# A change to a kernel

A Trainium2 kernel in raw Bass. Each change is traced through the code before it is run; then its result is given, and at the end why.

## The inputs

From the reference program:

~~~python
D_MODEL = 1024
BATCH = 1
SEQ = 256
DEPTH = 1
N_MEM = 256
MIX_WIDTH = D_MODEL
ML_HEADS = 4
ML_WIDTH = MIX_WIDTH // 2
ML_HEAD_DIM = ML_WIDTH // ML_HEADS
ML_CHUNK = 64
ML_CONV = 4
SWA_HEAD_DIM = 64
SWA_WIDTH = MIX_WIDTH - ML_WIDTH
SWA_HEADS = SWA_WIDTH // SWA_HEAD_DIM
SWA_KV_HEADS = SWA_HEADS // 4
SWA_GROUP = SWA_HEADS // SWA_KV_HEADS
SWA_KV_WIDTH = SWA_KV_HEADS * SWA_HEAD_DIM
WINDOW = 128
BLOCK = 128
REL_BUCKETS = 32
REL_MAX_DIST = 128
XA_HEADS = 4
XA_HEAD_DIM = D_MODEL // XA_HEADS
D_FF = 256 * ((8 * D_MODEL // 3 + 255) // 256)
FFN_CONV = 3
ALPHA = (2.0 * DEPTH) ** 0.25
BETA = (8.0 * DEPTH) ** -0.25
EPS = 1e-5
IN_SPLITS = (2 * ML_WIDTH, 3 * ML_WIDTH, 4 * ML_WIDTH, 4 * ML_WIDTH + ML_HEADS, 4 * ML_WIDTH + 2 * ML_HEADS, 4 * ML_WIDTH + 2 * ML_HEADS + SWA_WIDTH, 4 * ML_WIDTH + 2 * ML_HEADS + SWA_WIDTH + SWA_KV_WIDTH)
N_IN = IN_SPLITS[-1] + SWA_KV_WIDTH
f32 = jnp.float32
SC_WIDTH = D_MODEL // 4
SC_GROUPS = 4
SC_KERNEL = 3
def setup_inputs(seed=0):
    out = dict(first_inputs(seed))
    for name, value in second_inputs(seed + 1).items():
        if name != "x":
            out[name + "_2"] = value
    return out
def setup_inputs(seed=0):
    import zlib
    import numpy as np
    out = dict(_drawn_inputs(seed))
    spreads = {}
    factors = {'ml_conv_b': 8.0,
     'ml_i_bias': 42.468,
     'ml_norm_g': 4.99,
     'swa_sinks': 8.0,
     'ffn_conv_b': 5.156,
     'ssm_conv_b_2': 8.0,
     'ssm_d_2': 4.127,
     'ssm_norm_w_2': 5.217}
    for name, (base, spread) in spreads.items():
        noise = np.random.default_rng([zlib.crc32(name.encode()), seed]).standard_normal(out[name].shape)
        drawn = base * np.exp(spread * noise) if base else spread * noise
        out[name] = __import__('jax').numpy.asarray(drawn.astype(out[name].dtype))
    for name, factor in factors.items():
        out[name] = (out[name] * factor).astype(out[name].dtype)
    return out
~~~

## The kernel

This version passes the check below. Parts that the changes do not touch are left out, as marked.

~~~python
from contextlib import ExitStack
import numpy as np
import concourse.bass as bass
from concourse import mybir
F32 = mybir.dt.float32
F32R = mybir.dt.float32r
ALU = mybir.AluOpType
ACT = mybir.ActivationFunctionType
AX = mybir.AxisListType.X
T = 256
ALPHA = 2.0 ** 0.25
LN_EPS = 1e-5
RMS_EPS = 1e-6
BIG = 1e30
HALF = 4
NRAW = 6
NHL = 4
AHEAD = 2
VEC = {}
def _vec_layout():
    at = 0
    for name, n in (("ml_conv_w", 32), ("ml_conv_b", 8), ("ml_norm_g", 4), ("ln1_g", 8), ("ln1_b", 8),
                    ("ln2_g", 8), ("ln2_b", 8), ("ln3_g", 8), ("ln3_b", 8), ("ffn_conv_w", 132),
                    ("ffn_conv_b", 44), ("c", 8), ("mod_b", 48), ("g_pre_mix", 8), ("g_post_mix", 8),
                    ("g_pre_ffn", 8), ("g_post_ffn", 8), ("sc_conv_w", 6), ("ssm_conv_w", 24),
                    ("ssm_conv_b", 6), ("ssm_norm_w", 4), ("ssm_d", 4), ("sinks", 8), ("w_if", 64),
                    ("w_dt", 64), ("ib", 1), ("fb", 1), ("dtb", 1), ("alog", 1), ("rel", 8)):
        VEC[name] = at
        at += n
    return at
NV = _vec_layout()
CON = {"ident": 0, "mneg": 128, "mstrict": 256, "tri": 384, "ones": 512, "o1024": 640, "o128": 768,
       "o256": 896}
NC_ = 1024
class Queue:
    def __init__(self, sem):
        self.sem, self.n, self.todo, self.seen = sem, 0, [], {}
    def wait(self, *tokens):
        need = {}
        for t in tokens:
            if t is not None:
                k = id(t[0])
                if t[1] > self.seen.get(k, 0) and t[1] > need.get(k, (None, 0))[1]:
                    need[k] = t
        for k, (sem, v) in need.items():
            self.seen[k] = v
            self.todo.append(lambda e, s=sem, v=v: e.wait_ge(s, v))
    def do(self, fn, *tokens, inc=True):
        self.wait(*tokens)
        if not inc:
            self.todo.append(fn)
            return None
        self.n += 1
        self.todo.append(lambda e: fn(e).then_inc(self.sem, 1))
        return (self.sem, self.n)
    def now(self):
        return (self.sem, self.n)
class Bank:
    def __init__(self, ap):
        self.ap, self.free = ap, []
class Banks:
    def __init__(self, banks):
        self.banks, self.i = banks, 0
    def get(self):
        b = self.banks[self.i % len(self.banks)]
        self.i += 1
        return b
def build(nc, A, out):
    with ExitStack() as ctx:
        def sb(name, cols, dt=F32):
            return ctx.enter_context(nc.sbuf_tensor(name, [128, cols], dt))
        def sem(name):
            return ctx.enter_context(nc.semaphore(name))
        PE, AC, DV, SP, GP = (Queue(sem(n)) for n in ("s_pe", "s_act", "s_dve", "s_sp", "s_pool"))
        con = sb("con", NC_)
        vec = sb("vec", NV)
        raw = sb("raw", NRAW * 1024)
        hir = sb("hir", NHL * 1024, F32R)
        lor = sb("lor", NHL * 1024, F32R)
        X = sb("X", 2048)[:, :].rearrange("p (k t) -> p k t", t=T)
        INH = sb("INH", 2048, F32R)[:, :].rearrange("p (k t) -> p k t", t=T)
        INL = sb("INL", 2048, F32R)[:, :].rearrange("p (k t) -> p k t", t=T)
        HIH = sb("HIH", 22 * T, F32R)[:, :].rearrange("p (k t) -> p k t", t=T)
        HIL = sb("HIL", 22 * T, F32R)[:, :].rearrange("p (k t) -> p k t", t=T)
        SQ = sb("SQ", 1024)[:, :].rearrange("p (a n) -> p a n", a=2)
        st = sb("st", 4 * T)[:, :].rearrange("p (a t) -> p a t", t=T)
        FA_N = 58 * 256
        FA = sb("FA", FA_N)
        SMALL = sb("small", 448)
        MACC = sb("macc", 2048)
        bk = [Bank(ctx.enter_context(nc.psum_tensor(f"ps{i}", [128, 512], F32))[:, :]) for i in range(8)]
        lin, att = Banks(bk[0:3]), Banks(bk[3:8])
        ROWS = [SQ[:, i // 2, (i % 2) * T:(i % 2 + 1) * T] for i in range(4)] + [st[:, i, :] for i in range(3)]
        at = [0]
        def fa(blocks):
            v = FA[:, at[0] * 256:(at[0] + blocks) * 256]
            at[0] += blocks
            assert at[0] * 256 <= FA_N, at[0]
            return v
        def fat(blocks):
            return fa(blocks).rearrange("p (k t) -> p k t", t=T)
        def C(name, n=128, p=128):
            return con[0:p, CON[name]:CON[name] + n]
        def V(name, i=0, n=1, p=128):
            return vec[0:p, VEC[name] + i:VEC[name] + i + n]
        def act(o, i, f, *w, **kw):
            return AC.do(lambda e: e.activation(o, i, f, **kw), *w)
        def tt(o, a, b, op, *w):
            return DV.do(lambda e: e.tensor_tensor(o, a, b, op), *w)
        def ts(o, a, s1, s2, op0, op1, *w):
            if op1 is None:
                return DV.do(lambda e: e.tensor_scalar(o, a, s1, None, op0), *w)
            return DV.do(lambda e: e.tensor_scalar(o, a, s1, s2, op0, op1), *w)
        def stt(o, a, s, b, op0, op1, *w):
            return DV.do(lambda e: e.scalar_tensor_tensor(out=o, in0=a, scalar=s, in1=b, op0=op0, op1=op1), *w)
        def copy(o, i, *w):
            return DV.do(lambda e: e.tensor_copy(o, i), *w)
        def recip(o, i, *w):
            return DV.do(lambda e: e.reciprocal(o, i), *w)
        def rstd(o, v, eps, *w):
            t = ts(o, v, eps, None, ALU.add, None, *w)
            return t, recip(o, o, act(o, o, ACT.Sqrt, t))
        def mm(o, l, r, *w, start=True, stop=True, inc=False):
            return PE.do(lambda e: e.matmul(o, l, r, start=start, stop=stop, skip_group_check=True), *w, inc=inc)
        def tr(o, i, ident, *w, inc=False):
            return PE.do(lambda e: e.transpose(o, i, ident), *w, inc=inc)
        nsem = [0]
        def dma(o, i, *w, s=None, q=None):
            if s is None:
                nsem[0] += 1
                s = sem(f"s_d{nsem[0]}")
            q = q or SP
            q.wait(*w)
            q.todo.append(lambda e: e.dma_start(o, i).then_inc(s, 16))
            return (s, 16)
        t_con = dma(con[:, :], A["consts"])
        t_vec = dma(vec[:, :], A["vecs"])
        t_x = dma(X, A["xT"].rearrange("(k p) t -> p k t", p=128))
        plan = []
        mods = [(g, k) for g in range(6) for k in range(8)]
        def add_mod(n):
            for _ in range(n):
                if mods:
                    g, k = mods.pop(0)
                    plan.append((("mod", g, k), A["mod_w_2"][k * 128:(k + 1) * 128, g * 1024:(g + 1) * 1024], 0, None))
        def plain(w, c0, k0, n):
            return [(slice(0, 128), slice(0, n), slice(0, 256),
                     w[k0 * 128:(k0 + n) * 128, c0:c0 + 256].rearrange("(k p) c -> p k c", p=128))]
        def add(key, w, c0, kt, mod=0):
            for k0 in range(0, kt, HALF):
                n = min(HALF, kt - k0)
                plan.append(((key, k0), plain(w, c0, k0, n), n, True))
            add_mod(mod)
        def add2(key, w, c0, key1, w1, c1, kt=8, mod=0):
            for k0 in range(0, kt, HALF):
                plan.append(((key, k0), plain(w, c0, k0, HALF), HALF, True))
                plan.append(((key1, k0), plain(w1, c1, k0, HALF), HALF, True))
            add_mod(mod)
        w_in, w_out, w2 = A["w_in"], A["w_out"], A["w_in_2"]
# ... lines 160 to 164 left out
        for c in range(2):
            for k0 in (0, 4):
                parts = [(slice(0, 128), slice(0, 4), slice(128 * g, 128 * g + 128),
                          w_in[k0 * 128:(k0 + 4) * 128, 2056 + 256 * g + 128 * c:2056 + 256 * g + 128 * c + 128]
                          .rearrange("(k p) c -> p k c", p=128)) for g in range(2)]
                plan.append(((("sq", c), k0), parts, 4, "pairs"))
            add_mod(2)
        for c in range(2):
            add(("o", c), w_in, 1536 + 256 * c, 8, mod=2)
        for k0 in (0, 4):
            plan.append(((("mem", 0), k0), [(slice(0, 128), slice(0, 4), slice(0, 256),
                         A["memT"][k0 * 128:(k0 + 4) * 128, :].rearrange("(k p) t -> p k t", p=128))], 4, False))
        for c in range(8):
            add(("kv", c), A["xa_wkv"], 256 * c, 8, mod=1)
        for c in range(4):
            plan.append(((("wout", c), 0), plain(w_out, 256 * c, 0, 4), 4, True))
            parts = [(slice(64 * g, 64 * g + 64), slice(0, 4), slice(0, 256),
                      w_out[512 + 256 * g:768 + 256 * g, 256 * c:256 * c + 256]
                      .rearrange("(j p) c -> p j c", p=64)) for g in range(2)]
            plan.append(((("wout", c), 4), parts, 4, True))
            add_mod(2)
        add2(("xq", 0), A["xa_wq"], 0, ("xq", 1), A["xa_wq"], 256, mod=2)
# ... lines 187 to 198 left out
        P2 = {"scb": 0, "scc": 256, "scx": 512, "q": 768, "k": 1024, "v": 1280, "z0": 1536, "z1": 1792,
              "xs0": 2048, "xs1": 2304, "bc": 2560}
        assert not mods, mods
        add2(("q", 2), w2, P2["q"], ("k", 2), w2, P2["k"])
        for n in ("v", "xs0", "xs1", "bc", "scc", "scx", "scb", "z0", "z1"):
            add((n, 2), w2, P2[n], 8)
        for c in range(8):
            add(("gl", c), w2, 2824 + 256 * c, 8)
        for c in range(4):
            add(("gl", 8 + c), w2, 2824 + 2048 + 256 * c, 8)
            add(("ya", c), A["w_sc_out"], 256 * c, 2)
            add(("yb", c), A["w_sb_out"], 256 * c, 2)
            add(("yc", c), A["w_ssm_out"], 256 * c, 4)
        for c in range(4):
            add(("wo", c), A["w_o"], 256 * c, 8)
        for c in range(11):
            if c == 0:
                add2(("fi", 0), A["w_ffn_in"], 0, ("fi", 11), A["w_ffn_in"], 2816)
                continue
            add(("fi", c), A["w_ffn_in"], 256 * c, 8)
            add(("fi", 11 + c), A["w_ffn_in"], 2816 + 256 * c, 8)
        for c in range(4):
            add(("fo", c), A["w_ffn_out"], 256 * c, 22)
        rsem = [sem(f"s_r{i}") for i in range(NRAW)]
        rval = [0] * NRAW
        rfree = [[] for _ in range(NRAW)]
        hfree = [[] for _ in range(NHL)]
        where = {}
        loaded = [0]
        staged = [0]
        used = [0]
        nhl = [0]
        def rawv(s):
            return raw[:, s * 1024:(s + 1) * 1024].rearrange("p (k c) -> p k c", c=256)
        def hlv(tile, s):
            return tile[:, s * 1024:(s + 1) * 1024].rearrange("p (k c) -> p k c", c=256)
        MOD = SMALL[:, 168:424]
        SC = MOD[:, 64:72]
        GM = MOD[:, 72:104]
        t_sc = act(SC, V("c", n=8), ACT.Silu, t_vec)
        mfree = [[], []]
        t_md = []
        def mod_step(g, k, w, t):
            acc = MACC[:, (g % 2) * 1024:(g % 2) * 1024 + 1024]
            if k == 0:
                t = ts(acc, w, SC[:, 0:1], None, ALU.mult, None, t, t_sc, *mfree[g % 2])
            else:
                t = stt(acc, w, SC[:, k:k + 1], acc, ALU.mult, ALU.add, t, DV.now())
            if k == 7:
                b = att.get()
                PE.wait(t, t_con, *b.free)
                for j in range(8):
                    tm = mm(b.ap[:, j:j + 1], acc[:, j * 128:(j + 1) * 128], con[:, CON["ones"]:CON["ones"] + 1], inc=j == 7)
                mfree[g % 2] = [tm]
                tmd = tt(MOD[:, 8 * g:8 * g + 8], b.ap[:, 0:8], V("mod_b", 8 * g, 8), ALU.add, tm, t_vec)
                b.free = [tmd]
                t_md.append(tmd)
            return t
        def load():
            i = loaded[0]
            loaded[0] += 1
            s = i % NRAW
            if plan[i][3] is None:
                rval[s] += 16
                dma(raw[:, s * 1024:(s + 1) * 1024], plan[i][1], *rfree[s], s=rsem[s])
            for ps, ks, cs, src in plan[i][1] if plan[i][3] is not None else ():
                rval[s] += 16
                dma(rawv(s)[ps, ks, cs], src, *rfree[s], s=rsem[s])
            where[i] = (s, (rsem[s], rval[s]))
        def stage():
            i = staged[0]
            if i >= len(plan):
                return
            while loaded[0] <= min(i, len(plan) - 1):
                load()
            staged[0] += 1
            key, _, n, kind = plan[i]
            s, t = where[i]
            if kind is None:
                rfree[s] = [mod_step(key[1], key[2], raw[:, s * 1024:(s + 1) * 1024], t)]
                return
            src = rawv(s)[:, 0:n, :]
            if kind:
                h = nhl[0] % NHL
                nhl[0] += 1
                hi, lo, fr = hlv(hir, h)[:, 0:n, :], hlv(lor, h)[:, 0:n, :], hfree[h]
            else:
                h = None
                hi, lo, fr = HIH[:, key[1]:key[1] + n, :], HIL[:, key[1]:key[1] + n, :], []
            if kind == "pairs":
                for j in range(2):
                    sv = src.rearrange("p k (g j d) -> p k g j d", g=2, j=2)[:, :, :, j, :]
                    hv, lv = (x[:, :, 128 * j:128 * j + 128].rearrange("p k (g d) -> p k g d", g=2) for x in (hi, lo))
                    a = act(hv, sv, ACT.Copy, t, *fr)
                    b = tt(lv, sv, hv.bitcast(F32), ALU.subtract, t, a, *fr)
            else:
                a = act(hi, src, ACT.Copy, t, *fr)
                b = tt(lo, src, hi.bitcast(F32), ALU.subtract, t, a, *fr)
            rfree[s] = [a, b]
            where[i] = (h, a, b)
        def take(key, k0):
            while plan[used[0]][3] is None:
                used[0] += 1
            i = used[0]
            assert plan[i][0] == (key, k0), (plan[i][0], key, k0)
            used[0] += 1
            while staged[0] <= i:
                stage()
            n = sum(1 for p in plan[i + 1:staged[0]] if p[3] is not None)
            while n < AHEAD and staged[0] < len(plan):
                n += plan[staged[0]][3] is not None
                stage()
            return i
        def weights(key, k0):
            i = take(key, k0)
            h, a, b = where[i]
            return h, hlv(hir, h), hlv(lor, h), a, b
        class Inp:
            def __init__(self, hi, lo):
                self.hi, self.lo, self.tok, self.free = hi, lo, {}, []
            def put(self, k, n, src, *w):
                a = act(self.hi[:, k:k + n, :], src, ACT.Copy, *w, *self.free)
                b = tt(self.lo[:, k:k + n, :], src, self.hi[:, k:k + n, :].bitcast(F32), ALU.subtract,
                       a, *w, *self.free)
                for j in range(k, k + n):
                    self.tok[j] = (a, b)
                return b
        def three(o, lh, ll, rh, rl, start, stop):
            mm(o, lh, rh, start=start, stop=False)
            mm(o, lh, rl, start=False, stop=False)
            return PE.do(lambda e: e.matmul(o, ll, rh, start=False, stop=stop, skip_group_check=True), inc=stop)
        def linears(keys, kt, x, outs=None):
            bs = [lin.get() for _ in keys]
            default = lambda p: [(p[:, 0:256], "f", lambda w, k: w[:, k, 0:128]),
                                 (p[:, 256:512], "f", lambda w, k: w[:, k, 128:256])]
            oo = [(outs or default)(b.ap) for b in bs]
            first = [True] * len(keys)
            done = [None] * len(keys)
            for b in bs:
                PE.wait(*b.free)
            for k0 in range(0, kt, HALF):
                n = min(HALF, kt - k0)
                ws = []
                for key in keys:
                    ws.append(weights(key, k0))
                for k in range(n):
                    kk = k0 + k
                    last = kk == kt - 1
                    for c, (h, hi, lo, ta, tb) in enumerate(ws):
                        PE.wait(ta, tb, *x.tok[kk])
                        for o, kind, *rest in oo[c]:
                            if kind == "f":
                                cv = rest[0]
                                done[c] = three(o, cv(hi, k), cv(lo, k), x.hi[:, kk, :], x.lo[:, kk, :], first[c], last)
                            else:
                                tk = slice(rest[0] * 128, rest[0] * 128 + 128)
                                cv = rest[1]
                                done[c] = three(o, x.hi[:, kk, tk], x.lo[:, kk, tk], cv(hi, k), cv(lo, k), first[c], last)
                            first[c] = False
                        if k == n - 1:
                            if not last:
                                fn = PE.todo.pop()
                                hfree[h] = [PE.do(fn)]
                            else:
                                hfree[h] = [done[c]]
            return list(zip(bs, done))
        def linear(key, kt, x, outs=None):
            return linears([key], kt, x, outs)[0]
        def wide2(ap):
            return ap.rearrange("p (b t) -> p b t", t=T)
        ts_x = [(t_x,)] * 8
        xin = Inp(INH, INL)
        for k in range(0, 8, 4):
            xin.put(k, 4, X[:, k:k + 4, :], t_x)
        def conv2(o, ps, K, wname, bname, nb, i, *w):
            wv = lambda j, b: V(wname, j * nb + i + b)
            t = [None, None]
            for b in range(2):
                p = ps[:, b * T:(b + 1) * T]
                t[b] = act(o[:, b, :], p, ACT.Identity, *w, scale=wv(K - 1, b), bias=V(bname, i + b))
            t = [t[1], t[1]]
            for s in range(1, K):
                for b in range(2):
                    p = ps[:, b * T:(b + 1) * T]
                    t[b] = stt(o[:, b, s:T], p[:, 0:T - s], wv(K - 1 - s, b), o[:, b, s:T],
                               ALU.mult, ALU.add, t[b])
            return t
        KC = fat(8)
        VC = fa(8).rearrange("p (m c) -> p m c", m=2)
        base = at[0]
        QK = fat(8)
        VM = fa(4).rearrange("p (m c) -> p m c", m=2)
        OG = fat(4)
        SQT = fat(4)
        SKV = fat(2)
        SVT = SKV[:, 1, :].rearrange("p (m c) -> p m c", m=2)
        BI = fat(8)
        tmp0 = at[0]
        UC = SMALL[:, 0:8].rearrange("p (m h) -> p m h", m=2)
        g = lin.get()
        PE.wait(t_vec, t_x)
        for n in range(2):
            for k in range(8):
                tg = mm(g.ap[0:4, n * T:(n + 1) * T], vec[:, VEC["w_if"] + 8 * k + 4 * n:VEC["w_if"] + 8 * k + 4 * n + 4],
                        X[:, k, :], start=k == 0, stop=k == 7, inc=(n == 1 and k == 7))
        ig, fg, ab, ex, lf, Fc, U = (v[0:4, :] for v in ROWS)
        t1 = ts(ig, g.ap[0:4, 0:T], V("ib", p=4), None, ALU.add, None, tg, t_vec)
        t2 = ts(fg, g.ap[0:4, T:2 * T], V("fb", p=4), None, ALU.add, None)
        g.free = [t2]
# ... lines 408 to 417 left out
        def bias_table():
# ... lines 419 to 426 left out
            scr = nc.dram_tensor("toeplitz", [8, 128, 384], F32)
# ... lines 428 to 430 left out
            for h in range(8):
                src = bass.AP(tensor=sv.tensor, offset=h * 128 * 384 + 127, ap=[[383, 128], [1, 256]])
                ts_.append(dma(BI[:, h, :], src, t, q=GP))
            return ts_
        t_bi = bias_table()
# ... lines 436 to 451 left out
        b.free = [t_skv]
# ... lines 453 to 461 left out
        mix.free = [PE.now()]
# ... lines 463 to 468 left out
        def mem_kv():
            for c in range(4):
                b, t = linear(("kv", c), 8, mem)
                b.free = [act(KC[:, 2 * c:2 * c + 2, :], wide2(b.ap), ACT.Copy, t)]
                t_kc.append(b.free[0])
                yield
            for c in range(4):
                b, t = linear(("kv", 4 + c), 8, mem, lambda p: [
                    (p[:, 256 * m:256 * m + 256], "t", m, lambda w, k: w[:, k, :]) for m in range(2)])
                b.free = [act(VC[:, :, 256 * c:256 * c + 256], wide2(b.ap), ACT.Copy, t)]
                t_kc.append(b.free[0])
                yield
        at[0] = tmp0
        AR = fa(3).rearrange("p (h n) -> p h n", h=2)
        WW = fa(3).rearrange("p (h n) -> p h n", h=2)
        EM = fat(2)
        HH = fat(2)
        DN = fat(2)
        ml_end = at[0]
        def mlstm():
            b = att.get()
            PE.wait(t9, t_con, *b.free)
            for m in range(2):
                t = tr(b.ap[:, 4 * m:4 * m + 4], U[:, m * 128:m * 128 + 128], con[0:4, 0:4], inc=(m == 1))
            t_uc = copy(UC, b.ap[:, 0:8].rearrange("p (m h) -> p m h", m=2), t)
            b.free = [t_uc]
            fr = [*t_bi]
            for hp in range(2):
                h0 = 2 * hp
                bm, bf = att.get(), att.get()
                PE.wait(*bm.free, t10)
                for h in range(2):
                    tm = mm(bm.ap[:, h * T:(h + 1) * T], con[0:4, h0 + h:h0 + h + 1].to_broadcast([4, 128]), Mx, inc=h == 1)
                PE.wait(*bf.free, t_fm)
                for h in range(2):
                    tf = mm(bf.ap[:, h * T:(h + 1) * T], con[0:4, h0 + h:h0 + h + 1].to_broadcast([4, 128]), FM, inc=h == 1)
                m3 = wide2(bm.ap)
                mn = C("mneg").unsqueeze(1).to_broadcast([128, 2, 128])
                a1 = tt(AR[:, :, 0:128], m3[:, :, 0:128], mn, ALU.add, tm, *fr)
                a2 = tt(AR[:, :, 256:384], m3[:, :, 128:256], mn, ALU.add)
                a3 = copy(AR[:, :, 128:256], m3[:, :, 128:256])
                bm.free = [a3]
                t_em = act(EM, wide2(bf.ap), ACT.Exp, tf, *fr, scale=-1.0)
                bf.free = [t_em]
                tw = None
                for h in range(2):
                    act(WW[:, h, 0:256], AR[:, h, 0:256], ACT.Exp, a3, t_uc, *fr, scale=-1.0, bias=UC[:, 0, h0 + h:h0 + h + 1])
                    tw = act(WW[:, h, 256:384], AR[:, h, 256:384], ACT.Exp, scale=-1.0, bias=UC[:, 1, h0 + h:h0 + h + 1])
                yield
# ... lines 518 to 536 left out
                for h in range(2):
                    cs = slice((h0 + h) * 128, (h0 + h + 1) * 128)
                    mm(n3[:, h, :], VM[:, 0, cs], WW[:, h, 0:256], start=True, stop=False)
                    tn = mm(n3[:, h, 128:256], VM[:, 1, cs], WW[:, h, 256:384], start=False, stop=True, inc=h == 1)
                t = act(DN, d3, ACT.Abs, td, *fr)
                bd.free = [t]
                t = tt(DN, DN, EM, ALU.max, t, t_em)
# ... lines 544 to 551 left out
                bu.free = [tc]
                tq = act(DN, HH, ACT.Square, tc)
                yield
                bv = att.get()
                t = mm(bv.ap, C("o128"), DN.rearrange("p h t -> p (h t)"), tq, *bv.free, inc=True)
                t0, t = rstd(DN, wide2(bv.ap), LN_EPS, t)
                bv.free = [t0]
# ... lines 559 to 561 left out
                tp = mix.put(h0, 2, OG[:, h0:h0 + 2, :], to)
                fr = [tp, PE.now()]
                yield
        def swa():
            at[0] = tmp0
            LG = fa(6).rearrange("p (j n) -> p j n", j=4)
            PT = fa(6).rearrange("p (x j q) -> p x j q", x=3, j=4)
            SM = SMALL[:, 8:40]
            mx, nm, rs, es = (SM[:, 8 * i:8 * i + 8].rearrange("p (n j) -> p n j", n=2) for i in range(4))
            fr = [PE.now(), DV.now(), AC.now()]
            bo = [att.get(), att.get()]
            for gg in range(2):
                P = slice(64 * gg, 64 * gg + 64)
                ba, b0, b1 = bk[3 + (att.i) % 5], None, None
                b0 = att.get()
                if b0 in bo:
                    b0 = att.get()
                while b0 in bo:
                    b0 = att.get()
                PE.wait(*b0.free, t_sq, t_skv)
                for j in range(4):
                    t0 = mm(b0.ap[:, j * 128:(j + 1) * 128], SQT[P, j, 0:128], SKV[P, 0, 0:128], inc=j == 3)
                tl = stt(LG[:, :, 0:128], b0.ap.rearrange("p (j n) -> p j n", j=4), 0.125, BI[:, 4 * gg:4 * gg + 4, 128:256],
                         ALU.mult, ALU.add, t0, *t_bi, *fr)
                b0.free = [tl]
                for jj in range(2):
                    b1 = att.get()
                    while b1 in bo:
                        b1 = att.get()
                    PE.wait(*b1.free)
                    for j in range(2):
                        t1_ = mm(b1.ap[:, j * 256:(j + 1) * 256], SQT[P, 2 * jj + j, 128:256], SKV[P, 0, 0:256], inc=j == 1)
                    tl = stt(LG[:, 2 * jj:2 * jj + 2, 128:384], wide2(b1.ap), 0.125, BI[:, 4 * gg + 2 * jj:4 * gg + 2 * jj + 2, :],
                             ALU.mult, ALU.add, t1_)
                    b1.free = [tl]
                ta = DV.do(lambda e: e.tensor_reduce(mx[:, 0, :], LG[:, :, 0:128], AX, ALU.max), tl)
                ta = DV.do(lambda e: e.tensor_reduce(mx[:, 1, :], LG[:, :, 128:384], AX, ALU.max))
                sk = V("sinks", 4 * gg, 4)
                for n in range(2):
                    ta_ = tt(mx[:, n, :], mx[:, n, :], sk, ALU.max, ta)
                tn_ = ts(nm, mx, -1.0, None, ALU.mult, None, ta_)
                for n in range(2):
                    te = tt(es[:, n, :], sk, nm[:, n, :], ALU.add, tn_)
                for n in range(2):
                    for j in range(4):
                        v = LG[:, j, 0:128] if n == 0 else LG[:, j, 128:384]
                        tx = act(v, v, ACT.Exp, tn_, te, bias=nm[:, n, j:j + 1], accum_out=rs[:, n, j:j + 1])
                te = act(es, es, ACT.Exp)
                yield
                t = tt(rs, rs, es, ALU.add, tx, te)
                t = recip(rs, rs, t)
                for n in range(2):
                    for j in range(4):
                        v = LG[:, j, 0:128] if n == 0 else LG[:, j, 128:384]
                        tpr = ts(v, v, rs[:, n, j:j + 1], None, ALU.mult, None, t)
                yield
                for x in range(3):
                    bt = att.get()
                    while bt in bo:
                        bt = att.get()
                    PE.wait(*bt.free, tpr)
                    for j in range(4):
                        t = tr(bt.ap[:, j * 128:(j + 1) * 128], LG[:, j, x * 128:(x + 1) * 128], C("ident"), inc=j == 3)
                    tpt = act(PT[:, x, :, :], bt.ap.rearrange("p (j q) -> p j q", j=4), ACT.Copy, t, *fr)
                    bt.free = [tpt]
                yield
                PE.wait(tpt, *bo[0].free, *bo[1].free)
                mm(bo[0].ap[P, :], SVT[:, 0, P], PT[:, 0, :, :])
                mm(bo[1].ap[P, :], SVT[:, 0, P], PT[:, 1, :, :], start=True, stop=False)
                to = mm(bo[1].ap[P, :], SVT[:, 1, P], PT[:, 2, :, :], start=False, stop=True, inc=True)
                fr = [to, tpt]
            for n in range(2):
                tq = copy(SQT[:, :, n * 128:(n + 1) * 128], bo[n].ap.rearrange("p (j q) -> p j q", j=4), to)
                bo[n].free = [tq]
            mix.put(4, 4, SQT, tq)
            yield
        def interleave(main, filler):
            for _ in main:
                next(filler, None)
        fill = mem_kv()
        interleave(mlstm(), fill)
        interleave(swa(), fill)
        for _ in fill:
            pass
        ssum = [None]
        def resid(c, b, t, alpha=ALPHA):
            xc = X[:, 2 * c:2 * c + 2, :]
            t = stt(xc, xc, alpha, wide2(b.ap), ALU.mult, ALU.add, t, t_x)
            b.free = [t]
            return t
        sqf = [[], []]
        stb = {}
        def stats(c, src, t, mean):
            q = act(SQ[:, c % 2, :].rearrange("p (b t) -> p b t", t=T), src, ACT.Square, t, *sqf[c % 2])
            if c == 0:
                stb["b"] = att.get()
                PE.wait(t_con, *stb["b"].free)
            b = stb["b"].ap
            if mean:
                for j in range(2):
                    mm(b[:, 0:T], C("o1024"), src[:, j, :], t, start=c == 0 and j == 0, stop=c == 3 and j == 1)
            for j in range(2):
                tq = mm(b[:, T:2 * T], C("o1024"), SQ[:, c % 2, j * T:(j + 1) * T], q,
                        start=c == 0 and j == 0 and not mean, stop=c == 3 and j == 1, inc=j == 1)
            sqf[c % 2] = [tq]
            return tq
        def finish(mean, eps, t):
            b = stb["b"]
            if mean:
                a = copy(st[:, 0, :], b.ap[:, 0:T], t)
                a = tt(st[:, 2, :], st[:, 0, :], st[:, 0, :], ALU.mult, a)
                a = stt(st[:, 2, :], b.ap[:, T:2 * T], eps, st[:, 2, :], ALU.add, ALU.subtract, a)
                b.free = [a]
                a = ts(st[:, 2, :], st[:, 2, :], eps, None, ALU.max, None, a)
            else:
                a = ts(st[:, 2, :], b.ap[:, T:2 * T], eps, None, ALU.add, None, t)
                b.free = [a]
            return recip(st[:, 1, :], st[:, 2, :], act(st[:, 2, :], st[:, 2, :], ACT.Sqrt, a))
        def bc(i, n=2):
            return st[:, i, :].unsqueeze(1).to_broadcast([128, n, T])
        def scaled(c, dst, gcol, bcol, inp, a):
            for b_ in range(2):
                k = 2 * c + b_
                if inp is not None:
                    h = act(inp.hi[:, k, :], dst[:, b_, :], ACT.Identity, a, t_vec, *inp.free, scale=gcol(k), bias=bcol(k))
            for b_ in range(2):
                k = 2 * c + b_
                x = ts(dst[:, b_, :], dst[:, b_, :], gcol(k), bcol(k), ALU.mult, ALU.add, a, t_vec,
                       *([h] if inp is not None else []))
            return x, (h if inp is not None else None)
        def layer_norm(gn, bn, inp, t):
            t = finish(True, LN_EPS, t)
            out_ = []
            pend = []
            def low(c, x, h):
                xc = X[:, 2 * c:2 * c + 2, :]
                b = tt(inp.lo[:, 2 * c:2 * c + 2, :], xc, inp.hi[:, 2 * c:2 * c + 2, :].bitcast(F32), ALU.subtract,
                       x, h, *inp.free)
                for j in range(2 * c, 2 * c + 2):
                    inp.tok[j] = (h, b)
            for c in range(4):
                xc = X[:, 2 * c:2 * c + 2, :]
                a = tt(xc, xc, bc(0), ALU.subtract, t)
                a = tt(xc, xc, bc(1), ALU.mult, a)
                out_.append(a)
                for p in pend:
                    x, h = scaled(p, X[:, 2 * p:2 * p + 2, :], lambda k: V(gn, k), lambda k: V(bn, k), inp, out_[p])
                    if inp is not None:
                        low(p, x, h)
                pend = [c]
            x, h = scaled(3, X[:, 6:8, :], lambda k: V(gn, k), lambda k: V(bn, k), inp, out_[3])
            if inp is not None:
                low(3, x, h)
            return x
        for c in range(4):
            b, t = linear(("wout", c), 8, mix)
            t = resid(c, b, t)
            t = stats(c, X[:, 2 * c:2 * c + 2, :], t, True)
        x1 = Inp(INH, INL)
        x1.free = [PE.now()]
        layer_norm("ln1_g", "ln1_b", x1, t)
        at[0] = base
        QC = fat(8)
        PX = fa(4).rearrange("p (s n m) -> p s n m", s=2, n=2)
        PY = fa(4).rearrange("p (s m q) -> p s m q", s=2, m=2)
        SX = SMALL[:, 40:168]
        ph = [PE.now(), DV.now(), AC.now()]
        tqc = []
        two = linears([("xq", 0), ("xq", 1)], 8, x1)
        for c in range(4):
            b, t = two[c] if c < 2 else linear(("xq", c), 8, x1)
            tqc.append(copy(QC[:, 2 * c:2 * c + 2, :], wide2(b.ap), t, *ph))
            b.free = [tqc[-1]]
        oc = Inp(INH, INL)
        oc.free = [PE.now()]
        OCF = fat(8)
        def xattn():
            lg = {}
            pr = {}
            pf = [[], []]
            yf = [[], []]
            for i in range(6):
                if i < 4:
                    h = i
                    b = att.get()
                    PE.wait(*b.free, tqc[h], *t_kc)
                    for n in range(2):
                        for d in range(2):
                            t = mm(b.ap[:, n * T:(n + 1) * T], QC[:, 2 * h + d, n * 128:(n + 1) * 128], KC[:, 2 * h + d, :],
                                   start=d == 0, stop=d == 1, inc=(n == 1 and d == 1))
                    mxx, nmx, rsx = (SX[:, 32 * h + 2 * k:32 * h + 2 * k + 2] for k in range(3))
                    t = DV.do(lambda e, b=b, mxx=mxx: e.tensor_reduce(mxx, wide2(b.ap), AX, ALU.max), t, *ph)
# ... lines 754 to 762 left out
                if 1 <= i < 5:
# ... lines 764 to 766 left out
                    for m in range(2):
                        for n in range(2):
                            t = tr(b.ap[:, m * T + n * 128:m * T + n * 128 + 128], PX[:, h % 2, n, m * 128:m * 128 + 128],
                                   C("ident"), inc=(m == 1 and n == 1))
                    pf[h % 2] = [t]
                    pr[h] = act(PY[:, h % 2, :, :], wide2(b.ap), ACT.Copy, t, *yf[h % 2])
                    b.free = [pr[h]]
                if i >= 2:
# ... lines 775 to 777 left out
                    for d in range(2):
                        for m in range(2):
                            t = mm(b.ap[:, d * T:(d + 1) * T], VC[:, m, h * 256 + d * 128:h * 256 + d * 128 + 128],
                                   PY[:, h % 2, m, :], start=m == 0, stop=m == 1, inc=(d == 1 and m == 1))
                    yf[h % 2] = [t]
                    t = copy(OCF[:, 2 * h:2 * h + 2, :], wide2(b.ap), t, *ph)
# ... lines 784 to 793 left out
        x2.free = [PE.now()]
        layer_norm("ln2_g", "ln2_b", x2, t)
        at[0] = base
        NG = 3
        GA = [fat(2) for _ in range(NG)]
        GB = [fat(2) for _ in range(NG)]
        gfree = [[PE.now(), DV.now(), AC.now()] for _ in range(NG)]
        hid = Inp(HIH, HIL)
        hid.free = [PE.now()]
        two = linears([("up", 0), ("up", 11)], 8, x2)
        for c in range(11):
            s = c % NG
            b, t = linear(("up", c), 8, x2) if c else two[0]
            tc = conv2(GA[s], b.ap, 3, "ffn_conv_w", "ffn_conv_b", 44, 2 * c, t, *gfree[s])
            b.free = tc
            tgl = act(GA[s], GA[s], ACT.Gelu_apprx_tanh, *tc)
            b, t = linear(("up", 11 + c), 8, x2) if c else two[1]
            tc = conv2(GB[s], b.ap, 3, "ffn_conv_w", "ffn_conv_b", 44, 22 + 2 * c, t)
            b.free = tc
# ... lines 813 to 825 left out
        HB = fat(4)
# ... lines 827 to 835 left out
            def tail(c, a):
                hb = HB[:, 2 * (c % 2):2 * (c % 2) + 2, :]
                x, h = scaled(c, hb, gc, sc, inp, a)
                b = tt(inp.lo[:, 2 * c:2 * c + 2, :], hb, inp.hi[:, 2 * c:2 * c + 2, :].bitcast(F32), ALU.subtract, x, h,
                       *inp.free)
                hf[c % 2] = [b]
                for j in range(2 * c, 2 * c + 2):
                    inp.tok[j] = (h, b)
# ... lines 844 to 851 left out
        h1.free = [PE.now()]
        pre_norm(0, 0, h1, t_x3)
        at[0] = base2 = 0
        Z = fat(4)
        Q2, K2 = fat(2), fat(2)
        V2 = fa(2).rearrange("p (m c) -> p m c", m=2)
        XS = fat(4)
        BCT = fat(2)
        XD = fa(4).rearrange("p (m c) -> p m c", m=2)
        SCB, SCC = fat(2), fat(2)
# ... lines 862 to 872 left out
        bdt.free = [t]
# ... lines 874 to 889 left out
        DC = MOD[:, 128:160].rearrange("p (x m h) -> p x m h", x=2, m=2)
        b = att.get()
        PE.wait(*b.free, t_nac, t_dt)
        for x, src in enumerate((dt, nac)):
            for m in range(2):
                t = tr(b.ap[:, 16 * x + 8 * m:16 * x + 8 * m + 8], src[:, m * 128:(m + 1) * 128], con[0:8, 0:8], inc=(x == 1 and m == 1))
        t_dc = copy(MOD[:, 128:160], b.ap[:, 0:32], t)
        b.free = [t_dc]
        def ev(name, dst, func=None, got=None):
            b, t = got or linear((name, 2), 8, h1)
            if func is not None:
                t = act(dst, wide2(b.ap), func, t)
            else:
                t = copy(dst, wide2(b.ap), t)
            b.free = [t]
            return t
# ... lines 906 to 911 left out
        b.free = [t_v2]
        t_xs = []
        for i, (n, dst) in enumerate((("xs0", XS[:, 0:2, :]), ("xs1", XS[:, 2:4, :]), ("bc", BCT))):
            b, t = linear((n, 2), 8, h1)
            tc = conv2(dst, b.ap, 4, "ssm_conv_w", "ssm_conv_b", 6, 2 * i, t)
# ... lines 917 to 923 left out
        b.free = [t]
        b, t2_ = linear(("scx", 2), 8, h1)
        t = tt(SCC, SCC, wide2(b.ap), ALU.mult, t, t2_)
        b.free = [t]
# ... lines 928 to 936 left out
        b.free = [t]
# ... lines 938 to 941 left out
        GLS = fat(16)
        t_gl = {}
        def gates():
            for c in range(8):
                b, t = linear(("gl", c), 8, h1)
                t_gl[c] = act(GLS[:, 2 * c:2 * c + 2, :], wide2(b.ap), ACT.Sigmoid, t, *ph)
                b.free = [t_gl[c]]
                yield
        ZT = fa(3).rearrange("p (h n) -> p h n", h=2)
        LK = fa(3).rearrange("p (h n) -> p h n", h=2)
        LM = fa(3).rearrange("p (h n) -> p h n", h=2)
        tmp3 = at[0]
        def sbreak():
            fr = []
            ms = C("mstrict").unsqueeze(1).to_broadcast([128, 2, 128])
            for hp in range(2):
                b0 = [att.get(), att.get()]
                for h in range(2):
                    P = slice(64 * h, 64 * h + 64)
                    PE.wait(*b0[h].free, t_q2, t_k2)
                    mm(b0[h].ap[:, 0:256], K2[P, hp, 0:128], Q2[P, hp, :])
                    t = mm(b0[h].ap[:, 256:384], K2[P, hp, 128:256], Q2[P, hp, 128:256], inc=True)
                    tz = ts(ZT[:, h, :], b0[h].ap[:, 0:384], 0.125, None, ALU.mult, None, t, *fr)
                    b0[h].free = [tz]
                ta = act(LK, ZT, ACT.Abs, tz, *fr)
                t = act(LK, LK, ACT.Exp, ta, scale=-1.0)
                t = act(LK, LK, ACT.Ln, t, bias=1.0)
                t = stt(LK, ZT, 0.0, LK, ALU.max, ALU.add, t)
                tlm = ts(LM[:, :, 128:256], LK[:, :, 128:256], -1.0, None, ALU.mult, None, t, *fr)
                tlm = stt(LM[:, :, 0:128], LK[:, :, 0:128], -1.0, ms, ALU.mult, ALU.mult)
                tlm = stt(LM[:, :, 256:384], LK[:, :, 256:384], -1.0, ms, ALU.mult, ALU.mult)
# ... lines 973 to 991 left out
                for h in range(2):
                    P = slice(64 * h, 64 * h + 64)
# ... lines 994 to 998 left out
                yb.put(hp, 1, Q2[:, hp:hp + 1, :], t)
                fr = [t]
                yield
        def ssm():
            at[0] = tmp3
            ARs = fa(3).rearrange("p (h n) -> p h n", h=2)
            CBS = fa(2)[:, 0:384]
# ... lines 1006 to 1013 left out
            yield
            fr = []
            fc = []
            mn = C("mneg").unsqueeze(1).to_broadcast([128, 2, 128])
            for gi in range(2):
                P = slice(64 * gi, 64 * gi + 64)
# ... lines 1020 to 1025 left out
                for hp in range(2):
# ... lines 1027 to 1031 left out
                    m3 = wide2(b.ap)
                    tt(ARs[:, :, 0:128], m3[:, :, 0:128], mn, ALU.subtract, t, *fr)
                    tt(ARs[:, :, 256:384], m3[:, :, 128:256], mn, ALU.subtract)
                    t = copy(ARs[:, :, 128:256], m3[:, :, 128:256])
# ... lines 1036 to 1043 left out
                    for h in range(2):
# ... lines 1045 to 1047 left out
                        to_ = mm(bo.ap[P2_, 128:256], XD[:, 1, cs], ARs[:, h, 256:384], start=False, stop=True, inc=h == 1)
                    fr = [to_]
                    kb = h0 // 2
                    t = stt(XS[:, kb, :], XS[:, kb, :], V("ssm_d", kb), bo.ap[:, 0:256], ALU.mult, ALU.add, to_)
# ... lines 1052 to 1055 left out
                y2 = XS[:, 2 * gi:2 * gi + 2, :]
                tq = act(Z[:, 2 * gi:2 * gi + 2, :], y2, ACT.Square, t)
                yield
                b = att.get()
                PE.wait(*b.free, tq)
                for k in range(2):
                    t = mm(b.ap[:, 0:256], C("o256"), Z[:, 2 * gi + k, :], start=k == 0, stop=k == 1, inc=k == 1)
# ... lines 1063 to 1075 left out
        SGC = fat(2)
        TM = fat(2)
# ... lines 1078 to 1096 left out
        MO = fat(8)
        mof = [PE.now(), DV.now(), AC.now()]
        def post(key, kt, inp, gi, waits, last):
            for c in range(4):
                b, t = linear((key, c), kt, inp)
# ... lines 1102 to 1106 left out
            for c in range(4):
# ... lines 1108 to 1112 left out
                outs.append(a2)
                if last:
                    outs[-1] = dma(out.rearrange("(k p) t -> p k t", p=128)[:, 2 * c:2 * c + 2, :], X[:, 2 * c:2 * c + 2, :], a2)
            return outs
        o = post("wo", 8, mg, 16, mof, False)
        h2 = Inp(INH, INL)
        h2.free = [PE.now()]
        HB = MO[:, 0:4, :]
# ... lines 1121 to 1123 left out
        GT = [fat(2) for _ in range(NG)]
        UP = [fat(2) for _ in range(NG)]
        gfree = [[DV.now(), AC.now()] for _ in range(NG)]
        hd = Inp(HIH, HIL)
        hd.free = [PE.now()]
        two = linears([("fi", 0), ("fi", 11)], 8, h2)
        for c in range(11):
            s = c % NG
            b, t = linear(("fi", c), 8, h2) if c else two[0]
            tg = act(GT[s], wide2(b.ap), ACT.Silu, t, *gfree[s])
            b.free = [tg]
            b, t = linear(("fi", 11 + c), 8, h2) if c else two[1]
            t = tt(GT[s], GT[s], wide2(b.ap), ALU.mult, t, tg)
            b.free = [t]
# ... lines 1138 to 1140 left out
        SP.wait(*o)
        assert used[0] == len(plan)
        block = ctx.enter_context(nc.Block())
        @block.sync
        def _(e):
            for f in SP.todo:
                f(e)
        @block.tensor
        def _(e):
            for f in PE.todo:
                f(e)
        @block.gpsimd
        def _(e):
            for f in GP.todo:
                f(e)
        @block.scalar
        def _(e):
            for f in AC.todo:
                f(e)
        @block.vector
        def _(e):
            for f in DV.todo:
                f(e)
def _consts():
    c = np.zeros((128, NC_), np.float32)
    i = np.arange(128)
    c[:, 0:128] = np.eye(128)
    c[:, 128:256] = np.where(i[None, :] < i[:, None], BIG, 0.0)
    c[:, 256:384] = i[None, :] > i[:, None]
    c[:, 384:512] = i[:, None] > i[None, :]
    c[:, 512:640] = 1.0
    c[:, 640:768] = 1.0 / 1024
    c[:, 768:896] = 1.0 / 128
    c[:, 896:1024] = 1.0 / 256
    return c
def _buckets():
    c = np.zeros((40, 384), np.float32)
    d = 255 - np.arange(384)
    n = np.maximum(d, 0)
    nf = np.maximum(n, 1).astype(np.float32)
    large = 16 + (np.log(nf / np.float32(16)) / np.float32(np.log(8.0)) * np.float32(16)).astype(np.int32)
    bucket = np.where(n < 16, n, np.minimum(large, 31))
    ok = (d >= 0) & (d < 128)
    c[0:32] = (bucket[None, :] == np.arange(32)[:, None]) & ok[None, :]
    c[32:40] = np.where(ok, 0.0, -BIG)[None, :]
    return c
def _vecs(a):
    v = np.zeros((128, NV), np.float32)
    def cols(name, x):
        x = np.asarray(x).reshape(-1, 128).T
        v[:, VEC[name]:VEC[name] + x.shape[1]] = x
# ... lines 1192 to 1210 left out
def kernel(**inputs):
# ... lines 1212 to 1223 left out
    aps = {k: nc.dram_tensor(f"in_{k}", v.shape, mybir.dt.from_np(v.dtype), kind="ExternalInput").ap()
           for k, v in arrays.items()}
    out = nc.dram_tensor("out_T", (1024, 256), F32, kind="ExternalOutput").ap()
# ... lines 1227 to 1230 left out
~~~

## The check

Each version is built for the chip and then run in the instruction-level simulator with its race detector on. The run must end, and the outputs must be finite and agree with the reference within bounds. A version can fail by a data race, a semaphore race, a deadlock, NaN or inf, wrong values, a read of memory that it has not written, or a refusal by the build. The simulator fills memory that was never written with NaN and refuses most reads of bytes that still belong to an earlier tile.

## Change 1, to the kernel above

~~~diff
--- before.py
+++ after.py
@@ -15,7 +15,7 @@
 HALF = 4
 NRAW = 6
 NHL = 4
-AHEAD = 2
+AHEAD = 3
 VEC = {}
 def _vec_layout():
     at = 0
@@ -282,6 +282,8 @@
                 h = nhl[0] % NHL
                 nhl[0] += 1
                 hi, lo, fr = hlv(hir, h)[:, 0:n, :], hlv(lor, h)[:, 0:n, :], hfree[h]
+                assert fr is not None, "its last reader is not issued yet"
+                hfree[h] = None
             else:
                 h = None
                 hi, lo, fr = HIH[:, key[1]:key[1] + n, :], HIL[:, key[1]:key[1] + n, :], []
@@ -305,7 +307,7 @@
             while staged[0] <= i:
                 stage()
             n = sum(1 for p in plan[i + 1:staged[0]] if p[3] is not None)
-            while n < AHEAD and staged[0] < len(plan):
+            while n < AHEAD and staged[0] < len(plan) and (not plan[staged[0]][3] or hfree[nhl[0] % NHL] is not None):
                 n += plan[staged[0]][3] is not None
                 stage()
             return i
@@ -651,19 +653,32 @@
             return t
         sqf = [[], []]
         stb = {}
+        XS_SUM = st[:, 0:2, :]
         def stats(c, src, t, mean):
-            q = act(SQ[:, c % 2, :].rearrange("p (b t) -> p b t", t=T), src, ACT.Square, t, *sqf[c % 2])
+            q = act(SQ[:, int(c > 0), :].rearrange("p (b t) -> p b t", t=T), src, ACT.Square, t, *sqf[int(c > 0)])
             if c == 0:
                 stb["b"] = att.get()
-                PE.wait(t_con, *stb["b"].free)
+                stb["q"], stb["m"] = q, t
+                return q
             b = stb["b"].ap
+            if c < 3:
+                stb["q"] = tt(SQ[:, 0, :], SQ[:, 0, :], SQ[:, 1, :], ALU.add, q, stb["q"])
+                sqf[1] = [stb["q"]]
+                if mean:
+                    prev = X[:, 0:2, :] if c == 1 else XS_SUM
+                    stb["m"] = tt(XS_SUM, prev, src, ALU.add, t, stb["m"])
+                return stb["q"]
+            PE.wait(t_con, *stb["b"].free)
             if mean:
+                for i, part in enumerate((XS_SUM, src)):
+                    for j in range(2):
+                        tm = mm(b[:, 0:T], C("o1024"), part[:, j, :], t if i else stb["m"], start=i == 0 and j == 0,
+                                stop=i == 1 and j == 1, inc=i == 0 and j == 1)
+            for i in range(2):
                 for j in range(2):
-                    mm(b[:, 0:T], C("o1024"), src[:, j, :], t, start=c == 0 and j == 0, stop=c == 3 and j == 1)
-            for j in range(2):
-                tq = mm(b[:, T:2 * T], C("o1024"), SQ[:, c % 2, j * T:(j + 1) * T], q,
-                        start=c == 0 and j == 0 and not mean, stop=c == 3 and j == 1, inc=j == 1)
-            sqf[c % 2] = [tq]
+                    tq = mm(b[:, T:2 * T], C("o1024"), SQ[:, i, j * T:(j + 1) * T], q if i else stb["q"],
+                            start=i == 0 and j == 0 and not mean, stop=i == 1 and j == 1, inc=i == 1 and j == 1)
+            sqf[0] = sqf[1] = [tq]
             return tq
         def finish(mean, eps, t):
             b = stb["b"]
~~~

### Trace

1. The diff, hunk by hunk.
 - `AHEAD` goes from 2 to 3: staging depth over the four `hir`/`lor` slots and six raw slots.
 - `stage` asserts `fr is not None`, then sets `hfree[h] = None`.
 - The `take` loop stops when the next weight's slot is None.
 - `stats` keeps square sums in `SQ[:, 0, :]`, keeps the sum of x in `XS_SUM = st[:, 0:2, :]`, and issues its matmuls only at c = 3, into bank `stb["b"]`.

2. Slots in a single linear. Four weights are staged at the first take of i = 0: slots 0, 1, 2, 3, so n = 3. At `k == n - 1`, `hfree[h]` becomes the popped and re-added matmul with an increment, or `done[c]`. The take of i = 1 finds n = 2, sees `hfree[0]` set, and stages the next weight into slot 0. The same holds in the middle. At the end `staged[0] < len(plan)` is tested before `plan[staged[0]]` is indexed, so no index runs over.

3. Slots with two keys, such as ("fi", 0) and ("fi", 11). The first take holds i and has i+1..i+3 staged. The second take has n = 2 and the next slot is that of i, which is None, so the loop ends. Both slots are released in the k loop at k = 3, before the next k0. Can the mandatory `while staged[0] <= i` meet None? Weight i+1 is already staged when two are held, and a single take holds none, so the assertion does not fire in the printed callers. Mods and the `False` kind consume no slot and pass the condition. Staging never stops earlier than with depth 2, because n reaches at least 2 in the paired case; the mods are emitted no later than before.

4. Does deeper staging make a cycle? `act(hi, src, ..., t, *fr)` waits for a PE token whose matmul is already appended, which the None marker enforces. Raw slot i % 6 waits for `rfree[s]` of load i-6, whose stage was appended too. Every wait names an increment that is already in a list, so emission order is a valid execution order over the five queues. `PE.todo.pop()` still removes the last matmul of `three`, because `weights` and any `mod_step` run before the k loop. No deadlock follows.

5. Raw semaphores. Each load adds 16 per part to `rval[s]`, and the slot's next DMA waits for both readers of the last load, which themselves waited for the full count. The Trainium skill's DMA page warns that a shared semaphore with two transfers in flight can pass early at an intermediate count; here the parts of one slot are awaited only at their total. Closed.

6. Bank timing. `mod_step` calls `att.get()` at k = 7, and depth 3 moves that call. Could it take a bank of `bo` in `swa` after gg = 0 has written it? The filler has eight yields. `mlstm` shows three yields per pair, so at least six are used there. At most two kv linears remain, and they run at `swa`'s first two yields, before the first `bo` matmul, which comes after the third. That matmul waits for `bo[0].free` and `bo[1].free`, read at that point. The bank held by `stb` spans three wout linears with two mods each plus the lookahead; returning to it takes five gets, while those mods complete a group at most a couple of times. Closed for the printed parts.

7. Square sums. c = 0: ACT writes SQ[0] after `sqf[0]`. c = 1: ACT writes SQ[1], then DVE adds SQ[0] and SQ[1] after `q` and `stb["q"]`; `sqf[1]` is that add. c = 2: the square waits for the add, so SQ[1] is not overwritten while read, and the next add waits for the first through `stb["q"]`. c = 3: SQ[1] holds chunk 3 and SQ[0] holds chunks 0 to 2. The PE waits for `stb["q"]` before i = 0 and `q` before i = 1. Both `sqf` lists then hold `tq`, which the next series awaits. Every chunk counts once, and the add is [128, 512] on both operands.

8. Sum of x. c = 1: `X[:, 0:2, :] + src` into `XS_SUM`, waiting `t` and `stb["m"]`. c = 2: `XS_SUM + src`, waiting the former add. c = 3: the PE sums `XS_SUM` and `src`. The parts are four 256-column slices, each multiplied by 1/1024 ones: the total is right. Operands are SBUF fp32, legal for DVE and PE. X chunks are not modified before `finish`.

9. Who else owns st rows 0 and 1? Before the first layer norm they are `lf` and `Fc` of `ROWS`, used by the early gates. The first write to `XS_SUM` waits for the residual of wout chunk 1, which waits for a PE token after all `mlstm` matmuls. Earlier DVE readers precede that residual in the queue, and the wait on its DVE count covers their completion. For the next layer norm, the `bc(0)` and `bc(1)` reads are earlier DVE instructions under the same kind of wait. ACT touches only row 2 in `finish`. The `finish` copy into row 0 waits for `tq`, which follows the PE reads of `XS_SUM`; the Trainium skill's TensorE page says matmuls complete in program order.

10. PSUM bits. With mean, `start` at i = 0, j = 0 on columns 0:256 clears the bank's bits, as the Trainium skill's PSUM page states for `first_mm`. The columns 256:512 then start without the flag and overwrite, then accumulate for three more. Without mean, the square's first matmul has start true. No group in another bank clears them. `inc=i == 0 and j == 1` adds one unneeded increment whose token is dropped; `PE.n` still matches the semaphore. `PE.wait(... free)` now reads the list at c = 3, before the first write, so it sees the latest user.

11. Return values. c = 0 to 2 now return ACT or DVE tokens instead of a PE token. The wout loop overwrites `t` and passes only c = 3's `tq` to `layer_norm`. `x1.free = [PE.now()]` is still that last increment. The uses in `post`, `pre_norm` and the lines after `xattn` are left out and are not guessed at.

12. Forecast. No printed line yields a fault. The riskiest new access is the early DVE write of `XS_SUM` over st rows 0 and 1; it is closed by the waits `t, stb["m"]` at c = 1 and by `finish` waiting for `tq`. Next is slot reuse at depth 3, closed by the None marker and the loop condition. Remaining doubt sits in the omitted `stats` callers. A pass is expected.

Verdict before the run: it passes the check (chance of passing: 88 in 100).

### Result

The version passed the check.

## Why change 1 passed

A near version failed with a data race:

~~~text
RaceCondition: Single-core race (core 0)
WRITE(hir) without proper synchronization with prior op READ(hir) which is PE instruction #1267, but this WRITE is only synchronized with PE instructions through #1265.
Prior Instruction I-2322 :  PE Matmult out=[dt.float32@ps0_set:[[512, 128], [1, 256]]] in=[dt.float32r@INL_set:[[2048, 128], [1, 256]], dt.float32r@hir_set+2048:[[4096, 128], [1, 128]]] start_tensor_calc=False stop_tensor_calc=False tile_size=(128, 128) tile_position=(0, 0) 
[cut]
~~~

From that version to this one:

~~~diff
--- before.py
+++ after.py
@@ -283,4 +283,6 @@
                 nhl[0] += 1
                 hi, lo, fr = hlv(hir, h)[:, 0:n, :], hlv(lor, h)[:, 0:n, :], hfree[h]
+                assert fr is not None, "its last reader is not issued yet"
+                hfree[h] = None
             else:
                 h = None
@@ -306,5 +308,5 @@
                 stage()
             n = sum(1 for p in plan[i + 1:staged[0]] if p[3] is not None)
-            while n < AHEAD and staged[0] < len(plan):
+            while n < AHEAD and staged[0] < len(plan) and (not plan[staged[0]][3] or hfree[nhl[0] % NHL] is not None):
                 n += plan[staged[0]][3] is not None
                 stage()
~~~

The easiest place to break is slot reuse in a paired `linears` call, because `AHEAD` is 3 and `NHL` is 4. The first key's `weights` leaves four weights staged, itself included, and they fill all four `hir`/`lor` slots. The second key's `weights` finds n = 2 and would stage one more, into the first key's slot. The matmuls that read that slot are emitted only afterwards, in the k loop, so `hfree[h]` would still hold the previous user's token.

In this version `stage` sets `hfree[h] = None`, and `take` continues to an entry that consumes a slot only if `hfree[nhl[0] % NHL] is not None`. The slot therefore stays closed until `hfree[h] = [PE.do(fn)]` or `hfree[h] = [done[c]]` names the last reader.

The near version lacks both. Its message says a WRITE of `hir` is synchronized with PE only through #1265, while PE #1267 reads `hir_set+2048`, the third slot of 1024 columns. That fits a stale `hfree` token. The printed part of the message names neither the writer nor the call, so a paired call is the likely place. The rule comes from the code and the message: a refill must wait for the slot's latest reader, which must already be emitted when the wait is formed.

The new sums in `st` and `SQ` hold through `stb["q"]`, `stb["m"]` and `tq`.

The trace in hindsight. Step 3 decided it: it ran the paired call, found n = 2 with the first key's slot at None, and showed that the mandatory loop cannot meet the assertion.

Step 5 is false in "waits for both readers of the last load": after a mod load `rfree[s] = [mod_step(...)]` holds one token, for one reader.

The simulator pass settles the doubt about the left-out `stats` callers for this check, and the bank timing of step 6, whose "at most a couple of times" was an estimate. Step 6 also rested on a partly printed `mlstm`; its three printed yields per pair give the six as a lower bound. The chip was not run.

To carry over. When lookahead over a ring of slots is deepened, run the call that holds two slots before emitting any reader, and check that the refill cannot form its wait from the previous user's token.
